# A change to a kernel

A Trainium2 kernel in Tile. Each change is traced through the code before it is run; then its result is given, and at the end why.

## The reference

~~~python
import jax, jax.numpy as jnp
from jax import lax
import numpy as np
D_MODEL = 2048
BATCH = 1
SEQ = 256
DEPTH = 2
CHUNK = 64
MIX_A = D_MODEL
MIX_B = D_MODEL
MIX = MIX_A + MIX_B
H_A = 8
DV_A = MIX_A // H_A
DK_A = DV_A // 2
QK_A = H_A * DK_A
H_B = 8
DB = MIX_B // H_B
CONV_W = 4
LRU_C = 8.0
EPS = 1e-6
SEG_SIZES = [2 * QK_A, MIX_A, MIX_A, MIX_A, H_A, H_A, MIX_B, MIX_B]
SPLIT_AT = [int(s) for s in np.cumsum(SEG_SIZES)[:-1]]
N_IN = int(sum(SEG_SIZES))
kernel_name = "hymba_style_mlstm_rglru_trunk"
def rms_norm(x, g):
    x32 = x.astype(jnp.float32)
    y = x32 * lax.rsqrt(jnp.mean(x32 * x32, axis=-1, keepdims=True) + EPS)
    return (y * g.astype(jnp.float32)).astype(x.dtype)
def causal_dwconv(x, w):
    c = x.shape[-1]
    return lax.conv_general_dilated(
        x, w[:, None, :].astype(x.dtype), window_strides=(1,), padding=[(CONV_W - 1, 0)],
        dimension_numbers=("NWC", "WIO", "NWC"), feature_group_count=c)
def mlstm_chunkwise(q, k, v, i_pre, log_f):
    b_, s_, h_, dk = q.shape
    dv = v.shape[-1]
    nc = s_ // CHUNK
    def chunks(t):
        return t.reshape(b_, nc, CHUNK, h_, t.shape[-1]).transpose(1, 0, 3, 2, 4)
    def gchunks(t):
        return t.reshape(b_, nc, CHUNK, h_).transpose(1, 0, 3, 2)
    causal = jnp.tril(jnp.ones((CHUNK, CHUNK), dtype=bool))
    def step(carry, xs):
        c_st, n_st, m_st = carry
        qc, kc, vc, ic, fc = xs
        bcum = jnp.cumsum(fc, axis=-1)
        dmat = jnp.where(causal, bcum[..., :, None] - bcum[..., None, :] + ic[..., None, :], -jnp.inf)
        inter = bcum + m_st[..., None]
        m_t = jnp.maximum(inter, jnp.max(dmat, axis=-1))
        w_inter = jnp.exp(inter - m_t)
        sc = jnp.einsum("bhtk,bhsk->bhts", qc, kc) * jnp.exp(dmat - m_t[..., None])
        num = jnp.einsum("bhts,bhsv->bhtv", sc, vc) + w_inter[..., None] * jnp.einsum("bhtk,bhkv->bhtv", qc, c_st)
        den = jnp.sum(sc, axis=-1) + w_inter * jnp.einsum("bhtk,bhk->bht", qc, n_st)
        hc = num / jnp.maximum(jnp.abs(den), jnp.exp(-m_t))[..., None]
        b_last = bcum[..., -1]
        g = b_last[..., None] - bcum + ic
        m_new = jnp.maximum(b_last + m_st, jnp.max(g, axis=-1))
        decay = jnp.exp(b_last + m_st - m_new)
        wk = jnp.exp(g - m_new[..., None])
        c_new = decay[..., None, None] * c_st + jnp.einsum("bhs,bhsk,bhsv->bhkv", wk, kc, vc)
        n_new = decay[..., None] * n_st + jnp.einsum("bhs,bhsk->bhk", wk, kc)
        return (c_new, n_new, m_new), hc
    init = (jnp.zeros((b_, h_, dk, dv), jnp.float32),
            jnp.zeros((b_, h_, dk), jnp.float32),
            jnp.zeros((b_, h_), jnp.float32))
    _, hs = lax.scan(step, init, (chunks(q), chunks(k), chunks(v), gchunks(i_pre), gchunks(log_f)))
    return hs.transpose(1, 0, 3, 2, 4).reshape(b_, s_, h_, dv)
def rg_lru(x, w_a, b_a, w_x, b_x, lam):
    b_, s_, _ = x.shape
    xh = x.reshape(b_, s_, H_B, DB)
    r = jax.nn.sigmoid(jnp.einsum("bshi,hij->bshj", xh, w_a.astype(jnp.float32)).reshape(b_, s_, MIX_B)
                       + b_a.astype(jnp.float32))
    i = jax.nn.sigmoid(jnp.einsum("bshi,hij->bshj", xh, w_x.astype(jnp.float32)).reshape(b_, s_, MIX_B)
                       + b_x.astype(jnp.float32))
    log_a = -LRU_C * r * jax.nn.softplus(-lam.astype(jnp.float32))
    a = jnp.exp(log_a)
    u = x * i * jnp.sqrt(-jnp.expm1(2.0 * log_a))
    def combine(left, right):
        a1, h1 = left
        a2, h2 = right
        return a1 * a2, a2 * h1 + h2
    _, h = lax.associative_scan(combine, (a, u), axis=1)
    return h
def hybrid_layer(x, norm_g, w_in, i_bias, f_bias, qk_conv, head_norm_g,
                 lru_conv_w, lru_conv_b, w_a, b_a, w_x, b_x, lam, w_out):
    b_, s_, _ = x.shape
    f32 = jnp.float32
    u = rms_norm(x, norm_g)
    p = u @ w_in
    qk, v, o, z_a, ig, fg, xb, z_b = jnp.split(p, SPLIT_AT, axis=-1)
    qk = jax.nn.silu(causal_dwconv(qk, qk_conv))
    q, k = jnp.split(qk, 2, axis=-1)
    q = q.reshape(b_, s_, H_A, DK_A).astype(f32)
    k = k.reshape(b_, s_, H_A, DK_A).astype(f32) * (DK_A ** -0.5)
    v = v.reshape(b_, s_, H_A, DV_A).astype(f32)
    i_pre = ig.astype(f32) + i_bias.astype(f32)
    log_f = jax.nn.log_sigmoid(fg.astype(f32) + f_bias.astype(f32))
    h = mlstm_chunkwise(q, k, v, i_pre, log_f)
    h = h * jax.nn.sigmoid(o.astype(f32)).reshape(b_, s_, H_A, DV_A)
    mu = jnp.mean(h, axis=-1, keepdims=True)
    var = jnp.mean(jnp.square(h - mu), axis=-1, keepdims=True)
    h = ((h - mu) * lax.rsqrt(var + EPS)).reshape(b_, s_, MIX_A) * head_norm_g.astype(f32)
    y_a = h.astype(x.dtype) * jax.nn.silu(z_a)
    xc = causal_dwconv(xb, lru_conv_w) + lru_conv_b
    y_b = rg_lru(xc.astype(f32), w_a, b_a, w_x, b_x, lam).astype(x.dtype) * jax.nn.silu(z_b)
    return x + jnp.concatenate([y_a, y_b], axis=-1) @ w_out
def setup_inputs(seed: int = 0) -> dict:
    key = jax.random.key(seed)
    ks = jax.random.split(key, 20)
    f32 = jnp.float32
    n = lambda k, shp: jax.random.normal(k, shp, f32)
    u_lam = jax.random.uniform(ks[13], (DEPTH, MIX_B), f32, 0.9, 0.999)
    s_lam = u_lam ** (1.0 / LRU_C)
    return {
        "x": n(ks[0], (BATCH, SEQ, D_MODEL)),
        "norm_g": 1.0 + 0.02 * n(ks[1], (DEPTH, D_MODEL)),
        "w_in": n(ks[2], (DEPTH, D_MODEL, N_IN)) * (D_MODEL ** -0.5),
        "i_bias": 0.1 * n(ks[3], (DEPTH, H_A)),
        "f_bias": jnp.linspace(3.0, 6.0, H_A, dtype=f32)[None, :] + 0.1 * n(ks[4], (DEPTH, H_A)),
        "qk_conv": n(ks[5], (DEPTH, CONV_W, 2 * QK_A)) * (CONV_W ** -0.5),
        "head_norm_g": 1.0 + 0.02 * n(ks[6], (DEPTH, MIX_A)),
        "lru_conv_w": n(ks[7], (DEPTH, CONV_W, MIX_B)) * (CONV_W ** -0.5),
        "lru_conv_b": 0.02 * n(ks[8], (DEPTH, MIX_B)),
        "w_a": n(ks[9], (DEPTH, H_B, DB, DB)) * (DB ** -0.5),
        "b_a": 0.02 * n(ks[10], (DEPTH, MIX_B)),
        "w_x": n(ks[11], (DEPTH, H_B, DB, DB)) * (DB ** -0.5),
        "b_x": 0.02 * n(ks[12], (DEPTH, MIX_B)),
        "lam": jnp.log(s_lam) - jnp.log1p(-s_lam),
        "w_out": n(ks[14], (DEPTH, MIX, D_MODEL)) * (MIX ** -0.5),
        "final_g": 1.0 + 0.02 * n(ks[15], (D_MODEL,)),
    }
def reference(x, norm_g, w_in, i_bias, f_bias, qk_conv, head_norm_g,
              lru_conv_w, lru_conv_b, w_a, b_a, w_x, b_x, lam, w_out, final_g):
    for l in range(DEPTH):
        x = hybrid_layer(x, norm_g[l], w_in[l], i_bias[l], f_bias[l], qk_conv[l], head_norm_g[l],
                         lru_conv_w[l], lru_conv_b[l], w_a[l], b_a[l], w_x[l], b_x[l], lam[l], w_out[l])
    return rms_norm(x, final_g)
_drawn_inputs = setup_inputs
def setup_inputs(seed=0):
    import zlib
    import numpy as np
    out = dict(_drawn_inputs(seed))
    spreads = {}
    factors = {'i_bias': 27.637, 'head_norm_g': 4.782, 'b_a': 64.0, 'b_x': 39.946, 'final_g': 7.561}
    for name, (base, spread) in spreads.items():
        noise = np.random.default_rng([zlib.crc32(name.encode()), seed]).standard_normal(out[name].shape)
        drawn = base * np.exp(spread * noise) if base else spread * noise
        out[name] = __import__('jax').numpy.asarray(drawn.astype(out[name].dtype))
    for name, factor in factors.items():
        out[name] = (out[name] * factor).astype(out[name].dtype)
    return out
~~~

## The kernel

This version passes the check below. Parts that the changes do not touch are left out, as marked.

~~~python
from collections import deque
from contextlib import ExitStack
import concourse.bass as bass
import concourse.tile as tile
from concourse import mybir
from concourse._compat import with_exitstack
F32 = mybir.dt.float32
F32R = mybir.dt.float32r
AF = mybir.ActivationFunctionType
ALU = mybir.AluOpType
AX = mybir.AxisListType
PSUM = bass.MemoryType.PSUM
P = 128
D = 2048
T = 256
KT = D // P
DEPTH = 2
NH = 8
NG = 4
EPS = 1e-6
DK_SCALE = 128.0 ** -0.5
C_QK, C_V, C_O, C_Z, C_XB, C_ZB = 0, 2048, 4096, 6144, 8208, 10256
O_NG, O_HG, O_QKW, O_LW, O_LB, O_BA, O_BX, O_LAM, NPAR = 0, 16, 32, 96, 160, 176, 192, 208, 224
AHEAD = 3
LANDING = 4
BORDER = 7
def _nunits(item):
    return {"in": 4, "out": 2, "gate": 1, "last": 8}[item[0]]
def _sequence():
    def units(item):
        return [(item, j) for j in range(_nunits(item))]
# ... lines 32 to 50 left out
def _plan():
    return list(dict.fromkeys(item for item, _ in _sequence()))
def _blocks():
    at, n = {}, 0
    for item in _plan():
        for j in range(_nunits(item)):
            at[item, j] = n
            n += 1
    return at
def _by_channel(l, kind, g):
    return (kind, g) == ("zb", NG - 1)
@with_exitstack
def tile_trunk(ctx, tc, x, xt, par, gw, gb, ws, final_g, out):
    nc = tc.nc
    V, S, G, PE = nc.vector, nc.scalar, nc.gpsimd, nc.tensor
    const = ctx.enter_context(tc.tile_pool(name="const", bufs=1))
    wraw = ctx.enter_context(tc.tile_pool(name="wraw", bufs=3))
    wsp = ctx.enter_context(tc.tile_pool(name="wsp", bufs=4))
    act = ctx.enter_context(tc.tile_pool(name="act", bufs=1))
    work = ctx.enter_context(tc.tile_pool(name="work", bufs=1))
    small = ctx.enter_context(tc.tile_pool(name="small", bufs=2))
    dram = ctx.enter_context(tc.tile_pool(name="dram", bufs=1, space=bass.MemoryType.DRAM))
    psum = ctx.enter_context(tc.tile_pool(name="psum", bufs=1, space=PSUM))
    st = {"nload": 0, "credit": 0.0, "nprep": 0, "pair": 0, "aux": 0}
    def aux(name):
        st["aux"] = 1 - st["aux"]
        return psum.tile([P, 512], F32, tag=f"aux{st['aux']}", name=name, bufs=2)
    def new_acc():
        st["pair"] = 1 - st["pair"]
        return psum.tile([P, 2, 512], F32, tag=f"acc{st['pair']}", name="acc")
    warm = const.tile([P, 1], F32, name="warm")
    V.memset(warm, 0.0)
    S.copy(out=warm, in_=warm)
    xd = [dram.tile([P, 2, 512], F32, name=f"x_d{c}") for c in range(4)]
    def new_x_acc():
        st["xa"] = act.tile([P, 2, D], F32, tag="xacc", name="x_acc")
    def load_x_acc():
        new_x_acc()
        for c in range(4):
            nc.sync.dma_start(out=st["xa"][:, :, 512 * c : 512 * c + 512], in_=xd[c])
    def store_x(c):
        S.dma_start(out=xd[c], in_=st["xa"][:, :, 512 * c : 512 * c + 512])
# ... lines 93 to 96 left out
    pars = const.tile([P, DEPTH, NPAR], F32, name="pars")
    S.dma_start(out=pars[:, 0, 0:16], in_=par[:, 0:16])
    S.dma_start(out=pars[:, 0, 16:NPAR], in_=par[:, 16:NPAR])
    S.dma_start(out=pars[:, 1, :], in_=par[:, NPAR : 2 * NPAR])
    XTAGS = ("sA", "sC", "sD", "sE")
    def load_xt(c, b):
        if b == 0:
            xT_parts.append(work.tile([P, 4, T], F32, tag=XTAGS[c], name=f"xp{c}"))
        k = 4 * c + 2 * b
        nc.sync.dma_start(out=xT_parts[c][:, 2 * b : 2 * b + 2, :], in_=xtv[:, k : k + 2, :])
    def load_x(c):
        if c == 0:
            nc.sync.dma_start(out=gbs, in_=gb.rearrange("h (l c) -> h l c", l=DEPTH))
            for l in range(DEPTH):
                nc.sync.dma_start(out=gwr[l], in_=gw[l])
            new_ss()
        cs = slice(512 * c, 512 * c + 512)
        nc.sync.dma_start(out=st["xa"][:, :, cs], in_=xv[:, :, cs])
    def use_x(c):
        square_sum(c)
        store_x(c)
        if c == 3:
            st["x_in"] = True
    gbs = const.tile([NH, DEPTH, 2], F32, name="gbs")
    gwr = [small.tile([P, KT, 16], F32, tag="gwr", name=f"gwr{l}") for l in range(DEPTH)]
    ones = const.tile([NH, 1], F32, name="ones")
    G.memset(ones, 1.0)
    epst = const.tile([P, 1], F32, name="epst")
    G.memset(epst, EPS)
    def tt_(o, a, b, op):
        return V.tensor_tensor(out=o, in0=a, in1=b, op=op)
    def stt(o, a, s, b, op0, op1):
        return V.scalar_tensor_tensor(out=o, in0=a, scalar=s, in1=b, op0=op0, op1=op1)
    def ts_(o, a, s1, op0, s2=None, op1=None):
        if s2 is None:
            return V.tensor_scalar(out=o, in0=a, scalar1=s1, scalar2=None, op0=op0)
        return V.tensor_scalar(out=o, in0=a, scalar1=s1, scalar2=s2, op0=op0, op1=op1)
    def log1p_exp_half(x_, tl):
        z = tl("z")
        stt(z, x_, -1.0, x_, ALU.mult, ALU.min)
        S.activation(out=z, in_=z, func=AF.Exp)
        d = tl("d")
        ts_(d, z, 2.0, ALU.add)
        V.reciprocal(out=d, in_=d)
        s = tl("s")
        tt_(s, z, d, ALU.mult)
        s2 = z
        tt_(s2, s, s, ALU.mult)
        p = d
        ts_(p, s2, 1.0 / 15, ALU.mult)
        for c in (13, 11, 9, 7, 5, 3):
            stt(p, p, 1.0 / c, s2, ALU.add, ALU.mult)
        stt(p, p, 1.0, s, ALU.add, ALU.mult)
        return p
    sp4 = const.tile([P, DEPTH, 16], F32, name="sp4")
    sp8 = const.tile([P, DEPTH, 16], F32, name="sp8")
    lam = pars[:, :, O_LAM : O_LAM + 16]
    def tl_lam(nm):
        return small.tile([P, DEPTH, 16], F32, tag=f"lam_{nm}", name=f"lam_{nm}", bufs=1)
    def lam_gen():
        ql = log1p_exp_half(lam, tl_lam)
        nl = tl_lam("n")
        ts_(nl, lam, -4.0, ALU.mult, 0.0, ALU.max)
        stt(sp4, ql, 8.0, nl, ALU.mult, ALU.add)
        ts_(sp8, sp4, -2.0, ALU.mult)
        yield 1.5
    def order(ins, prev):
        tc.add_manual_dep(ins.ins, prev.ins.name,
                          mybir.DependencyInfo(mybir.DependencyClass.NoSync, mybir.DependencyReason.DATA),
                          reason="an order of the program")
    def here(ins, after="wL"):
        order(ins, st[after])
    bg = deque()
    timed = []
    def pump(budget):
        st["credit"] = min(st["credit"] + budget, budget)
        i = 0
        while i < len(bg) and st["credit"] > 0:
            try:
                c = next(bg[i])
            except StopIteration:
                del bg[i]
                continue
            if c is None:
                break
            if c == "wait":
                i += 1
            else:
                st["credit"] -= c
    def require(key):
        i = 0
        while key not in st:
            i = step(i)
    def step(i):
        i %= len(bg)
        try:
            return i + 1 if next(bg[i]) == "wait" else 0
        except StopIteration:
            del bg[i]
            return 0
    def drain():
        i = 0
        while bg:
            i = step(i)
    halves = []
    seq, blocks = _sequence(), _blocks()
    def load_unit(hf):
        n = st["nload"]
        st["nload"] += 1
        item, j = hf["at"]
        raw = hf["box"]["raw"] = wraw.tile([P, 2048], F32, tag="raw", name="raw")
        if n < 4:
# ... lines 209 to 223 left out
    def add_unit(mms, before=None, after=None, paired=False, own=None):
        box = {}
        halves.append([dict(box=box, i=i, mm=mms[i], split=None, paired=paired, own=own and own[i],
                            before=before if i == 0 else None, after=after if i == 1 else None) for i in range(2)])
    def prepare(hf):
# ... lines 229 to 241 left out
        if hf["own"]:
            H, L = hf["own"]()
        else:
            H = wsp.tile([P, 2, 512], F32R, tag="H", name="wH")
            L = wsp.tile([P, 2, 512], F32R, tag="L", name="wL")
        for o in ((slice(0, 1), slice(1, 2)) if n == 0 else (slice(0, 2),)):
            st["wH"] = S.copy(out=H[:, o], in_=r[:, o])
            st["wL"] = tt_(L[:, o], r[:, o], H.bitcast(F32)[:, o], ALU.subtract)
        hf["split"] = (H.rearrange("p s n -> p (s n)"), L.rearrange("p s n -> p (s n)"))
# ... lines 251 to 267 left out
    def mm_b(acc, k0, first, last):
        def f(H, L):
            Hv = H.rearrange("p (k c) -> p k c", k=4)
            Lv = L.rearrange("p (k c) -> p k c", k=4)
            ps = acc()
            xs = st["x"]
            for W, part in ((Hv, 0), (Lv, 1)):
                for k in range(4):
                    moving = xs[:, k0 + k].rearrange("p a t -> p (a t)") if part == 0 else xs[:, k0 + k, 0, :]
                    for ct in range(2):
                        PE.matmul(ps[:, ct, T * part : 2 * T], W[:, k, P * ct : P * ct + P], moving,
                                  start=first and k == 0 and part == 0, stop=last and k == 3 and part == 1,
                                  skip_group_check=True)
        return f
    def chunk_in(l, kind, g, postfn, beforefn=None):
        def make_acc():
            box = {}
            def acc():
                if "t" not in box:
                    box["t"] = new_acc()
                return box["t"]
            return acc
# ... lines 290 to 303 left out
    def bc(ap2, n):
        return ap2.unsqueeze(1).to_broadcast([P, n, T])
    rb_d = [dram.tile([2, P], F32, name=f"rb_d{l}") for l in range(DEPTH)]
    def rms_stats(l):
        ss = st["ss"]
        ms = small.tile([P, 2], F32, tag="ms", name="ms")
        V.tensor_reduce(out=ms, in_=ss, axis=AX.X, op=ALU.add)
        rows = small.tile([P, 32], F32, tag="rstd", name="rstd")
        G.memset(rows, 0.0)
        rstd = rows[:, 0:2]
        S.activation(out=rstd, in_=ms, func=AF.Sqrt, bias=epst, scale=1.0 / D)
        V.reciprocal(out=rstd, in_=rstd)
        st["rstd", l] = rstd
        turned = small.tile([P, 32], F32, tag="rstdT", name="rstdT", bufs=1)
# ... lines 318 to 320 left out
    def rms_bcast(l):
        rb = small.tile([P, T], F32, tag="rb", name="rb", bufs=1)
        G.dma_start(out=rb, in_=rb_d[l].rearrange("t p -> (t p)").partition_broadcast(P))
        st["rb", l] = rb
    def new_ss():
        st["ss"] = small.tile([P, 2, 4], F32, tag="ss", name="ss", bufs=1)
    def square_sum(c):
        for t in range(2):
            junk = work.tile([P, 512], F32, tag="sF", name="junk")
            S.activation(out=junk, in_=st["xa"][:, t, 512 * c : 512 * c + 512], func=AF.Square,
                         accum_out=st["ss"][:, t, c : c + 1])
    def conv(x_, o, ct, wcol, l, bias):
        wv = pars[:, l, wcol : wcol + 4]
        if bias is None:
            S.activation(out=o[:, ct, :], in_=x_[:, ct, :], func=AF.Copy, scale=wv[:, 3:4])
        else:
            S.activation(out=o[:, ct, :], in_=x_[:, ct, :], func=AF.Identity, scale=wv[:, 3:4], bias=bias)
        for d in (1, 2, 3):
            stt(o[:, ct, d:T], x_[:, ct, 0 : T - d], wv[:, 3 - d : 4 - d], o[:, ct, d:T], ALU.mult, ALU.add)
    def new_tok():
        return work.tile([P, 4, 4, 2, 32], F32, tag="tok", name="tok")
    def by_block(tok, t):
        return tok[:, :, :, t, :].rearrange("p m c j -> p c m j")
    def to_channels(l, acc):
        require(("rstd", l))
        rstd = st["rstd", l]
        tok = new_tok()
        for t in range(2):
            S.activation(out=by_block(tok, t), in_=acc[:, t, :].rearrange("p (c m j) -> p c m j", c=4, m=4),
                         func=AF.Copy, scale=rstd[:, t : t + 1])
        return swapped(tok)
    def swapped(tok, blk=None):
        if blk is None:
            blk = work.tile([P, 4, 256], F32, tag="blk", name="blk")
        fr = work.tile([P, 4, 4, 2, 32], F32, tag="fr", name="fr", bufs=2)
        V.transpose(out=blk.rearrange("p m n -> p (m n)"), in_=tok.rearrange("p m c t j -> p (m c t j)"))
        moved = dram.tile([P, 4, 256], F32, tag="moved", name="moved", bufs=2)
        for a in range(4):
            nc.sync.dma_start(out=moved[:, a].rearrange("(m j) n -> j m n", m=4), in_=blk[32 * a : 32 * a + 32])
        G.dma_start(out=fr.rearrange("p a c t i -> p a (c t i)"), in_=moved)
        return fr
    def pieces(fr):
        return fr.rearrange("p a c t i -> p (c t) a i")
    def whole(t_):
        return t_.rearrange("p c (t a i) -> p (c t) a i", t=2, a=4)
    def split_channels(fr, scale, H, L):
        ch = new_tok().rearrange("p m c t j -> p m (c t j)")
        for ct in range(4):
            S.activation(out=ch[:, ct].rearrange("p (t a i) -> p t a i", t=2, a=4),
                         in_=fr[:, :, ct].rearrange("p a t i -> p t a i"), func=AF.Copy, scale=scale[:, ct : ct + 1])
        S.copy(out=H, in_=ch)
        tt_(L, ch, H.bitcast(F32), ALU.subtract)
    def joined(fr):
        ch = work.tile([P, 4, T], F32, tag="ch", name="ch")
        S.copy(out=whole(ch), in_=pieces(fr))
        return ch
    def evac_b(l, o, acc):
        require(("rb", l))
        S.copy(out=o, in_=acc[:, :, 0:T])
        tt_(o, o, acc[:, :, T : 2 * T], ALU.add)
        tt_(o, o, bc(st["rb", l], 2), ALU.mult)
        st["credit"] -= 1.2
    nG_d = [dram.tile([NH, T], F32, name=f"nG_d{l}") for l in range(DEPTH)]
    def gates(l):
        gr = gwr[l]
        st["gwp"] = []
        for i in range(2):
            gwp = act.tile([P, KT // 2, 104], F32R, tag=("yaH", "yaL")[i], name="gwp")
            G.memset(gwp.bitcast(F32), 0.0)
            kts = slice(8 * i, 8 * i + 8)
            for s in range(2):
                hs, ls = slice(32 * s, 32 * s + 8), slice(64 + 32 * s, 72 + 32 * s)
                S.copy(out=gwp[:, :, hs], in_=gr[:, kts, 8 * s : 8 * s + 8])
                tt_(gwp[:, :, ls], gr[:, kts, 8 * s : 8 * s + 8], gwp.bitcast(F32)[:, :, hs], ALU.subtract)
            st["gwp"].append(gwp)
    def gates_mm(l):
        ps = aux("ps_g")
        for kt in range(KT):
            m = PE.matmul(ps[0:104, :], st["gwp"][kt // 8][:, kt % 8, :], st["x"][:, kt].rearrange("p a t -> p (a t)"),
                          start=kt == 0, stop=kt == KT - 1)
            if kt == 0:
                order(m, st["mm"])
        st["ps_g"] = ps
    def gates_gen(l):
        ps, rb = st["ps_g"], st["rb", l]
        scs = work.tile([P, 8, T], F32, tag="xcs", name="scs")
        def sc(nm):
            return scs[0:NH, "ifzsd".index(nm), :]
        gi, x_ = sc("i"), sc("f")
        t_ = sc("z")
        here(tt_(x_, ps[32:40, T : 2 * T], rb[32:40, :], ALU.mult))
        tt_(gi, ps[32:40, 0:T], rb[32:40, :], ALU.mult)
        tt_(x_, x_, gi, ALU.add)
        tt_(t_, ps[96:104, 0:T], rb[96:104, :], ALU.mult)
        stt(x_, x_, gbs[:, l, 1:2], t_, ALU.add, ALU.add)
        t_ = sc("s")
        tt_(gi, ps[0:8, 0:T], rb[0:8, :], ALU.mult)
        for rows, half in ((slice(0, 8), slice(T, 2 * T)), (slice(64, 72), slice(0, T))):
            tt_(t_, ps[rows, half], rb[rows, :], ALU.mult)
            tt_(gi, gi, t_, ALU.add)
        yield 0.6
        q = log1p_exp_half(x_, sc)
        yield 4
        ts_(q, q, -2.0, ALU.mult)
        stt(x_, x_, 0.0, q, ALU.min, ALU.add)
        Fc = sc("z")
        V.tensor_tensor_scan(out=Fc, data0=ones.to_broadcast([NH, T]), data1=x_, initial=0.0, op0=ALU.mult, op1=ALU.add)
        sT = scs[0:64, 5, :]
        G.memset(sT, 0.0)
        stt(sT[0:8, :], gi, gbs[:, l, 0:1], Fc, ALU.add, ALU.subtract)
        Gm = sc("s")
        V.tensor_tensor_scan(out=Gm, data0=sT[0:8, :], data1=sT[0:8, :], initial=0.0, op0=ALU.max, op1=ALU.max)
        stt(sT[32:40, :], Fc, -1.0, Gm, ALU.mult, ALU.subtract)
        nG = sc("d")
        ts_(nG, Gm, -1.0, ALU.mult)
        nc.gpsimd.dma_start(out=nG_d[l], in_=nG)
        st["sT"], st["sb"] = sT, scs[0:64, 6, :]
        yield 3
    def gates_tr(l):
        sT = st["sT"]
        for _ in range(2):
            yield "wait"
        sb = st["sb"]
        V.transpose(out=sb, in_=sT)
        sv = sb.rearrange("p (t a i) -> p t a i", t=2, a=4)
        at = [small.tile([P, 2, NH], F32, tag=f"at{q_}", name=f"at{q_}", bufs=1) for q_ in range(2)]
        for q_ in range(2):
            for a in range(4):
                rows = slice(32 * a, 32 * a + 32)
                G.dma_start(out=at[q_][rows], in_=sv[32 * q_ : 32 * q_ + 32, :, a, 0:NH])
        yield 0.3
        for _ in range(LANDING + 2):
            yield "wait"
        here(S.activation(out=at[1], in_=at[1], func=AF.Exp), "wH")
        st["aT", l], st["em", l] = at
    def e_gen(l, g):
        nb = small.tile([P, 2, T], F32, tag="nb", name="nb", bufs=1)
        src = nG_d[l][2 * g : 2 * g + 2, :].rearrange("h t -> (h t)").partition_broadcast(P)
        nc.gpsimd.dma_start(out=nb.rearrange("p h t -> p (h t)"), in_=src)
        yield None
        yield None
        while ("aT", l) not in st:
            yield "wait"
        E = small.tile([P, 2, 384], F32, tag="E", name="E", bufs=1)
        aT = st["aT", l]
        for h in range(2):
            hd = 2 * g + h
            e = ts_(E[:, h, 0:256], nb[:, h, :], aT[:, 0, hd : hd + 1], ALU.add, 0.0, ALU.min)
            if h == 0:
                here(e)
            ts_(E[:, h, 256:384], nb[:, h, 128:256], aT[:, 1, hd : hd + 1], ALU.add, 0.0, ALU.min)
        yield 0.7
        S.activation(out=E, in_=E, func=AF.Exp)
        for h in range(2):
            for o in (0, 256):
                G.affine_select(out=E[:, h, o : o + 128], in_=E[:, h, o : o + 128], pattern=[[1, 128]],
                                compare_op=ALU.is_ge, fill=0.0, base=0, channel_multiplier=-1)
        st["E", l, g] = E
        yield 0.1
    def mm3(o, aH, aL, bH, bL, first=True, last=True):
        PE.matmul(o, aH, bH, start=first, stop=False)
        PE.matmul(o, aH, bL, start=False, stop=False)
        PE.matmul(o, aL, bH, start=False, stop=last)
    def o_post(l, g, acc):
        if g > 0:
            require(("lru", l, g - 1))
        so = work.tile([P, 2, 512], F32, tag="sA", name="so")
        require(("rstd", l))
        rstd = st["rstd", l]
        for t in range(2):
            S.activation(out=so[:, t, :], in_=acc[t], func=AF.Sigmoid, scale=rstd[:, t : t + 1])
        st["so", l, g] = so
    def v_post(l, g, acc):
        vH = work.tile([P, 2, 2, 258], F32R, tag="sB", name="vH")
        vL = work.tile([P, 2, 2, 258], F32R, tag="sF", name="vL")
        require(("rstd", l))
        rstd = st["rstd", l]
        G.memset(vH.bitcast(F32)[:, :, :, 256:258], 1.0)
        G.memset(vL.bitcast(F32)[:, :, :, 256:258], 0.0)
        for t in range(2):
            av = acc[t].rearrange("p (h c) -> p h c", h=2)
            S.activation(out=vH[:, t, :, 0:256], in_=av, func=AF.Copy, scale=rstd[:, t : t + 1])
            stt(vL[:, t, :, 0:256], av, rstd[:, t : t + 1], vH.bitcast(F32)[:, t, :, 0:256], ALU.mult, ALU.subtract)
        st["v", l, g] = (vH, vL)
    def qk_post(l, g, acc):
        bg.append(e_gen(l, g))
        fr = to_channels(l, acc)
        def gen():
            for _ in range(LANDING):
                yield "wait"
            ch = joined(fr)
            yield 0.3
            qc = work.tile([P, 4, T], F32, tag="c4", name="qc", bufs=2)
            sg = work.tile([P, 4, T], F32, tag="sC", name="qsg")
            for ct in range(4):
                conv(ch, qc, ct, O_QKW + 4 * (8 * (ct % 2) + 2 * g + ct // 2), l, None)
                yield 1.2
            S.activation(out=sg, in_=qc, func=AF.Sigmoid)
            tt_(qc, qc, sg, ALU.mult)
            yield 1.2
            q = work.tile([P, 4, 2, T], F32R, tag="qs", name="qks")
# ... lines 522 to 524 left out
            for _ in range(3):
                yield "wait"
            while ("E", l, g) not in st or ("v", l, g) not in st:
                yield "wait"
            E, em, so, (vH, vL) = st["E", l, g], st["em", l], st["so", l, g], st["v", l, g]
            Pt = work.tile([P, 2, 384], F32, tag="Pt", name="Pt")
            for h in range(2):
                for b in range(2):
                    n_ = T - P * b
                    ps, ss_, ts__ = aux("ps_S"), slice(P * b, P * b + P), slice(P * b, T)
                    both = ps[:, 0 : 2 * n_].rearrange("p (a t) -> p a t", a=2)
                    PE.matmul(both, q[:, 2 * h + 1, 0, ss_], q[:, 2 * h, :, ts__], start=True, stop=False,
                              skip_group_check=True)
                    PE.matmul(ps[:, 0:n_], q[:, 2 * h + 1, 1, ss_], q[:, 2 * h, 0, ts__], start=False, stop=True,
                              skip_group_check=True)
                    part = slice(T * b, T * b + n_)
                    stt(Pt[:, h, part], ps[:, n_ : 2 * n_], DK_SCALE, E[:, h, part], ALU.mult, ALU.mult)
                    stt(E[:, h, part], ps[:, 0:n_], DK_SCALE, E[:, h, part], ALU.mult, ALU.mult)
                tt_(Pt[:, h, :], Pt[:, h, :], E[:, h, :], ALU.add)
                yield 1.0
            PH = work.tile([P, 2, 384], F32R, tag="sD", name="PH")
            PL = work.tile([P, 2, 384], F32R, tag="sC", name="PL")
# ... lines 547 to 549 left out
            for _ in range(3):
                yield "wait"
            hh = work.tile([P, 2, 2, 256], F32, tag="sE", name="hh")
            mv = small.tile([P, 2, 2, 2], F32, tag="mv", name="mv", bufs=1)
            for h in range(2):
# ... lines 555 to 562 left out
                for t in range(2):
                    pn = pns[t]
                    dn = small.tile([P, 1], F32, tag="dn", name="dn")
                    stt(dn, pn[:, 256:257], -1.0, em[:, t, 2 * g + h : 2 * g + h + 1], ALU.mult, ALU.max)
                    tt_(dn, dn, pn[:, 256:257], ALU.max)
                    V.reciprocal(out=dn, in_=dn)
                    stt(hh[:, t, h, :], pn[:, 0:256], dn, so[:, t, 256 * h : 256 * h + 256], ALU.mult, ALU.mult)
                    bs = small.tile([P, 6], F32, tag="bs", name="bs")
# ... lines 571 to 573 left out
            sd = small.tile([P, 2, 2], F32, tag="sd", name="sd", bufs=1)
            S.activation(out=sd, in_=mv[:, :, :, 1], func=AF.Sqrt, bias=epst)
            V.reciprocal(out=sd, in_=sd)
            for hd in range(2):
                for t in range(2):
                    ts_(hh[:, t, hd, :], hh[:, t, hd, :], mv[:, t, hd, 0:1], ALU.subtract, sd[:, t, hd : hd + 1],
                        ALU.mult)
            st["hn", l, g] = hh
            yield 1.0
        bg.append(gen())
    def z_post(l, g, acc):
# ... lines 585 to 587 left out
        sz = work.tile([P, 2, 512], F32, tag="sC", name="sz")
        za = work.tile([P, 2, 512], F32, tag="sD", name="za")
        for t in range(2):
            S.activation(out=sz[:, t, :], in_=acc[:, t, :], func=AF.Sigmoid, scale=rstd[:, t : t + 1])
            stt(za[:, t, :], acc[:, t, :], rstd[:, t : t + 1], sz[:, t, :], ALU.mult, ALU.mult)
        yH = act.tile([P, 4, T], F32R, tag="yaH", name="yaH")
        yL = act.tile([P, 4, T], F32R, tag="yaL", name="yaL")
        st["ya", l, g] = (yH, yL)
        def gen():
            hh = st["hn", l, g]
            tok = new_tok()
            for t in range(2):
                tt_(by_block(tok, t), hh[:, t].rearrange("p h (c m j) -> p (h c) m j", c=2, m=4),
                    za[:, t, :].rearrange("p (c m j) -> p c m j", c=4, m=4), ALU.mult)
            st["hz", l, g] = True
            fr = swapped(tok)
            yield 2.6
            for _ in range(LANDING):
                yield "wait"
            split_channels(fr, pars[:, l, O_HG + 4 * g : O_HG + 4 * g + 4], yH, yL)
            yield 1.2
            st["yT", l, g] = True
        bg.append(gen())
    def xb_post(l, g, acc):
        fr = to_channels(l, acc)
        def gen():
            for _ in range(LANDING):
                yield "wait"
            ch = joined(fr)
            yield 0.3
            xc = work.tile([P, 4, T], F32, tag="c4", name="xc", bufs=2)
            xs = work.tile([P, 4, 2, T], F32R, tag="xcs", name="xcs")
# ... lines 620 to 630 left out
    def gate_half(l, g, which):
        def f(H, L):
# ... lines 633 to 635 left out
            o_t = work.tile([P, 4, T], F32, tag="sA" if which == 0 else "sB", name=f"gate{which}")
            for b in range(2):
                ps = aux("ps_gt")
                for j in range(2):
                    jl = slice(P * j, P * j + P)
                    o = ps[:, T * j : T * j + T]
                    for i in range(2):
                        ib = 2 * b + i
                        for W, a in ((Hv, 0), (Hv, 1), (Lv, 0)):
                            PE.matmul(o, W[:, ib, jl], xs[:, ib, a, :], start=j == 0 and i == 0 and W is Hv and a == 0,
                                      stop=i == 1 and W is Lv, skip_group_check=True)
                for j in range(2):
                    ct = 2 * b + j
                    off = (O_BA if which == 0 else O_BX) + 4 * g + ct
                    st["sig"] = S.activation(out=o_t[:, ct, :], in_=ps[:, T * j : T * j + T], func=AF.Sigmoid,
                                             bias=pars[:, l, off : off + 1])
            st["gate", which] = o_t
        return f
    def gate_post(l, g):
        def gen():
            xc, _ = st["xc", l, g]
            r, ig = st["gate", 0], st["gate", 1]
            Dt = work.tile([P, 4, T], F32, tag="sC", name="Dt")
            for ct in range(4):
                tix = 4 * g + ct
                e = S.activation(out=Dt[:, ct, :], in_=r[:, ct, :], func=AF.Exp, scale=sp8[:, l, tix : tix + 1])
                order(e, st["sig"])
                if ct % 2:
                    yield 0.7
            for ct in range(4):
                tix = 4 * g + ct
                S.activation(out=r[:, ct, :], in_=r[:, ct, :], func=AF.Tanh, scale=sp4[:, l, tix : tix + 1])
                if ct % 2:
                    yield 0.7
            a = work.tile([P, 4, T], F32, tag="sD", name="a")
            yield 0
            tt_(ig, ig, xc, ALU.mult)
            yield 1.1
            ts_(Dt, Dt, 0.5, ALU.mult, 0.5, ALU.add)
            yield 0.6
            stt(a, r, 1.0, Dt, ALU.add, ALU.mult)
            yield 1.1
            stt(Dt, a, 2.0, Dt, ALU.subtract, ALU.mult)
            yield 1.1
            S.activation(out=r, in_=r, func=AF.Sqrt, scale=4.0)
            ts_(a, Dt, -2.0, ALU.mult, -1.0, ALU.add)
            yield 0.6
            stt(ig, ig, -1.0, Dt, ALU.mult, ALU.mult)
# ... lines 684 to 686 left out
            for ct in range(4):
                V.tensor_tensor_scan(out=xc[:, ct, :], data0=a[:, ct, :], data1=ig[:, ct, :], initial=0.0,
                                     op0=ALU.mult, op1=ALU.add)
                yield 0.6
            st["lru", l, g] = True
        bg.append(gen())
    def zb_post(l, g, acc):
        fr = to_channels(l, acc)
        def gen():
            for _ in range(LANDING):
                yield "wait"
            while ("lru", l, g) not in st or ("hz", l, g) not in st:
                yield "wait"
            xc, _ = st["xc", l, g]
            sg = work.tile([P, 4, T], F32, tag="sE", name="zsg")
            zb = work.tile([P, 4, T], F32, tag="ch", name="zb")
            yH = act.tile([P, 4, T], F32R, tag="ybH", name="ybH")
            yL = act.tile([P, 4, T], F32R, tag="ybL", name="ybL")
            S.activation(out=whole(sg), in_=pieces(fr), func=AF.Sigmoid)
            tt_(whole(zb), whole(sg), pieces(fr), ALU.mult)
            yield 1.2
# ... lines 708 to 714 left out
            st["yb", l, g] = (yH, yL)
            st["ybT", l, g] = True
        bg.append(gen())
    def zb_post_c(l, g, acc, s_):
        if s_ == 0:
            require(("hz", l, g))
            st["zb", l, g] = work.tile([P, 4, T], F32, tag="sE", name="zb")
            yH = act.tile([P, 4, T], F32R, tag="ybH", name="ybH")
            yL = act.tile([P, 4, T], F32R, tag="ybL", name="ybL")
# ... lines 724 to 728 left out
        def gen():
            xc, _ = st["xc", l, g]
            sg = work.tile([P, 2, T], F32, tag="sF", name="zsg")
            S.activation(out=sg, in_=zb[:, sl_, :], func=AF.Sigmoid)
            tt_(sg, zb[:, sl_, :], sg, ALU.mult)
            yield 0.6
# ... lines 735 to 738 left out
            if s_ == 1:
                st["ybT", l, g] = True
            yield 0.6
        bg.append(gen())
    def split_xT(l, c, src, kts):
        for j, kt in enumerate(kts):
            ng = pars[:, l, O_NG + kt : O_NG + kt + 1]
            xn = st["x_n"]
            S.activation(out=xn[:, kt, 0, :], in_=src[:, j, :], func=AF.Copy, scale=ng)
            stt(xn[:, kt, 1, :], src[:, j, :], ng, xn.bitcast(F32)[:, kt, 0, :], ALU.mult, ALU.subtract)
    def new_xT():
        st["x_n"] = act.tile([P, KT, 2, T], F32R, tag="x", name="x_s")
    def gate_before(l, g):
        require(("xc", l, g))
        if g == NG - 1:
            load_x_acc()
    def out_chunk(l, g, c):
        box = {}
        def acc():
            if "t" not in box:
                box["t"] = new_acc()
            return box["t"]
        cs = slice(512 * c, 512 * c + 512)
        def postfn():
            ps = acc()
            if g < NG - 1:
                stage = act.tile([P, 2, 512], F32, tag="stage", name="stage")
                S.copy(out=stage, in_=ps)
                G.dma_start(out=xd[c], in_=stage, accum_op=ALU.add)
                return
            if c == 0:
# ... lines 770 to 772 left out
            if c % 2:
                two = work.tile([P, 2, 1024], F32, tag="qs", name="tokblk")
# ... lines 775 to 779 left out
            if c == 3:
                tt_(xs, xs, ps, ALU.add)
            for t in range(2):
                xt_ = x_acc[:, t, cs].rearrange("p (c m j) -> p c m j", c=4, m=4)
                if c == 3:
                    S.copy(out=by_block(tok, t), in_=xt_)
                else:
                    tt_(by_block(tok, t), xt_, ps[:, t, :].rearrange("p (c m j) -> p c m j", c=4, m=4), ALU.add)
            if c < 3:
                tt_(xs, xs, ps, ALU.add)
            fr = swapped(tok, blk)
            square_sum(c)
            store_x(c)
            def split():
                xn = st["x_n"][:, 4 * c : 4 * c + 4]
                split_channels(fr, pars[:, l + 1, O_NG + 4 * c : O_NG + 4 * c + 4], xn[:, :, 0, :], xn[:, :, 1, :])
                st["xT", l + 1, c] = True
            timed.append((st["n"] + BORDER, split))
        for half_src in range(2):
# ... lines 799 to 803 left out
    def layer_start(l):
        def before(u):
            if l > 0:
                st["x"] = st["x_n"]
                assert ("xT", l, u) in st
        return before
    def emit_in(l, kind, g):
        def first_gen(acc):
            while "x_in" not in st:
                yield None
            gates(l)
# ... lines 815 to 820 left out
            for _ in range(5 - 3 * l):
                yield None
            yield from gates_gen(l)
            if l == 0:
                yield from lam_gen()
            yield from gates_tr(l)
        posts = {"o": o_post, "v": v_post, "qk": qk_post, "xb": xb_post, "z": z_post,
                 "zb": zb_post_c if _by_channel(l, kind, g) else zb_post}
# ... lines 829 to 833 left out
    def last_out(l, g):
# ... lines 835 to 838 left out
        def load_fg():
            for i, tag in enumerate(("sA", "sC")):
                t_ = work.tile([P, 1024], F32, tag=tag, name=f"fg{i}")
                G.dma_start(out=t_, in_=final_g[1024 * i : 1024 * i + 1024].partition_broadcast(P))
                fg.append(t_)
        def acc(c, t):
            if (c, t) not in accs:
                if c < 2:
                    a = new_acc()
                    accs[c, 0], accs[c, 1] = a[:, 0, :], a[:, 1, :]
                else:
                    accs[c, t] = aux("acc_x")
            return accs[c, t]
        def products(o, kp, t, H, L, cs, start, stop):
            Hv = H.rearrange("p (k c) -> p k c", k=2)
            Lv = L.rearrange("p (k c) -> p k c", k=2)
            yH, yL = st["ya" if kp < 2 else "yb", l, g]
            tsl = slice(P * t, P * t + P)
            for k in range(2):
                kt = 2 * (kp % 2) + k
                PE.matmul(o, yH[:, kt, tsl], Hv[:, k, cs], start=start and k == 0, stop=False)
                PE.matmul(o, yH[:, kt, tsl], Lv[:, k, cs], start=False, stop=False)
                PE.matmul(o, yL[:, kt, tsl], Hv[:, k, cs], start=False, stop=stop and k == 1)
        def mms(kp, c, t, H, L):
            products(acc(c, t), kp, t, H, L, slice(0, 512), kp == 0, kp == (1 if (c, t) == (3, 1) else 3))
        def add(c, t, ps, at=0):
            xs = st["xa"][:, t, 512 * c + at : 512 * c + at + ps.shape[-1]]
            tt_(xs, xs, ps, ALU.add)
            return xs
        def square(xs, t, slot):
            junk = work.tile([P, 512], F32, tag="sF", name="junk")
            S.activation(out=junk[:, 0 : xs.shape[-1]], in_=xs, func=AF.Square,
                         accum_out=st["ssf"][:, t, slot : slot + 1])
        def add_in(c, t):
            xs = add(c, t, acc(c, t))
            square(xs, t, c)
            if c < 3:
                G.tensor_tensor(out=xs, in0=xs, in1=fg[c // 2][:, 512 * (c % 2) : 512 * (c % 2) + 512], op=ALU.mult)
        def last_columns():
            for b in range(2):
                cs = slice(256 * b, 256 * b + 256)
                ps = new_acc()[:, 0, 0:256]
                for kp in (2, 3):
                    products(ps, kp, 1, *kept[kp][3], cs, kp == 2, kp == 3)
                square(add(3, 1, ps, 256 * b), 1, 3 + b)
        def finish(t):
            ms = small.tile([P, 1], F32, tag="ms", name="ms")
            V.tensor_reduce(out=ms, in_=st["ssf"][:, t, 0 : 4 + t], axis=AX.X, op=ALU.add)
            rs = small.tile([P, 1], F32, tag="rs", name="rs")
            S.activation(out=rs, in_=ms, func=AF.Sqrt, bias=epst, scale=1.0 / D)
            V.reciprocal(out=rs, in_=rs)
            for c in (2, 0, 3, 1):
# ... lines 891 to 894 left out
                elif c == 2:
                    ts_(xs, xs, rs, ALU.mult)
                else:
                    S.activation(out=xs, in_=xs, func=AF.Copy, scale=rs)
                (S if (c, t) == (1, 1) else nc.sync).dma_start(out=ov[:, t, cs], in_=xs)
        def half_fn(kp, c):
            def f(H, L):
                if kp == 0 and c == 0:
                    st["ssf"] = small.tile([P, 2, 5], F32, tag="ssf", name="ssf", bufs=1)
# ... lines 904 to 913 left out
                if c == 0:
                    early = small.tile([P, 1], F32, tag="early", name="early", bufs=1)
                    S.activation(out=early, in_=st["ssf"][:, 0, 0:1], func=AF.Sqrt)
                if c == 3:
                    add(3, 1, acc(3, 1))
                    finish(0)
                    for c_ in range(3):
# ... lines 921 to 926 left out
        def own(c):
            def f():
                if c == 0:
                    st["own"] = act.tile([P, 4, 2, 2, 512], F32R, tag="x", name="w_own")
                return st["own"][:, c, 0], st["own"][:, c, 1]
            return f
# ... lines 933 to 938 left out
    for item in dict.fromkeys(i for i, _ in seq):
# ... lines 940 to 950 left out
        units[item] = halves
    order_ = [dict(hf, at=(item, j)) for item, j in seq for hf in units[item][j]]
    nprep = 0
    for n, hf in enumerate(order_):
        st["n"] = n
        while nprep < len(order_) and nprep <= n + AHEAD:
            while st["nload"] < len(order_) // 2 and st["nload"] <= (nprep + 5) // 2:
                load_unit(order_[2 * st["nload"]])
            prepare(order_[nprep])
# ... lines 960 to 964 left out
        if hf["after"]:
            hf["after"]()
        while timed and timed[0][0] <= n:
            timed.pop(0)[1]()
        pump(1.05 if len(bg) <= 2 else 2.6)
# ... lines 970 to 986 left out
    def out(l, g, c):
        for src in range(2):
            units.append([("w_out", l, (sl(2048 * src + 512 * g + 256 * i, 256), [sl(512 * c, 512)]))
                          for i in range(2)])
# ... lines 991 to 1005 left out
def _layout(i):
    import numpy as np
    f = {k: np.asarray(v) for k, v in i.items()}
    def cols(a):
        return a.reshape(DEPTH, KT, P).transpose(2, 0, 1)
    def taps(a):
        return a.reshape(DEPTH, 4, KT, P).transpose(3, 0, 2, 1).reshape(P, DEPTH, KT * 4)
    par = np.concatenate([cols(f["norm_g"]), cols(f["head_norm_g"]), taps(f["qk_conv"]), taps(f["lru_conv_w"]),
                          cols(f["lru_conv_b"]), cols(f["b_a"]), cols(f["b_x"]), cols(f["lam"])], axis=2)
    x = f["x"].reshape(T, D)
    gw = f["w_in"][:, :, 8192:8208].reshape(DEPTH, KT, P, 16).transpose(0, 2, 1, 3)
# ... lines 1017 to 1031 left out
def kernel(**inputs):
# ... lines 1033 to 1039 left out
    for name, a in _layout(inputs).items():
        a = _np.ascontiguousarray(a)
        arrays[f"in_{name}_dram"] = a
        args.append(nc.dram_tensor(f"in_{name}_dram", a.shape, _mybir.dt.from_np(a.dtype), kind="ExternalInput").ap())
    args.append(nc.dram_tensor("out_0_dram", (T, D), _mybir.dt.from_np(_np.dtype("float32")), kind="ExternalOutput").ap())
# ... lines 1045 to 1049 left out
~~~

## The check

Each version is built for the chip and then run in the instruction-level simulator with its race detector on. The run must end, and the outputs must be finite and agree with the reference within bounds. A version can fail by a data race, a semaphore race, a deadlock, NaN or inf, wrong values, a read of memory that it has not written, or a refusal by the build. The simulator fills memory that was never written with NaN and refuses most reads of bytes that still belong to an earlier tile. Tile gives a tile its slot at its first write; tiles of one tag take their slots in the order in which the code first writes them, while other ready work may be reordered; a deadlock over slots is found when the kernel is built.

## Change 1, to the kernel above

~~~diff
--- before.py
+++ after.py
@@ -131,22 +131,27 @@
         if s2 is None:
             return V.tensor_scalar(out=o, in0=a, scalar1=s1, scalar2=None, op0=op0)
         return V.tensor_scalar(out=o, in0=a, scalar1=s1, scalar2=s2, op0=op0, op1=op1)
-    def log1p_exp_half(x_, tl):
+    def log1p_exp_half(x_, tl, pause):
         z = tl("z")
         stt(z, x_, -1.0, x_, ALU.mult, ALU.min)
         S.activation(out=z, in_=z, func=AF.Exp)
+        yield pause
         d = tl("d")
         ts_(d, z, 2.0, ALU.add)
         V.reciprocal(out=d, in_=d)
         s = tl("s")
         tt_(s, z, d, ALU.mult)
+        yield pause
         s2 = z
         tt_(s2, s, s, ALU.mult)
         p = d
         ts_(p, s2, 1.0 / 15, ALU.mult)
         for c in (13, 11, 9, 7, 5, 3):
             stt(p, p, 1.0 / c, s2, ALU.add, ALU.mult)
+            if c in (13, 7):
+                yield pause
         stt(p, p, 1.0, s, ALU.add, ALU.mult)
+        yield pause
         return p
     sp4 = const.tile([P, DEPTH, 16], F32, name="sp4")
     sp8 = const.tile([P, DEPTH, 16], F32, name="sp8")
@@ -154,7 +159,7 @@
     def tl_lam(nm):
         return small.tile([P, DEPTH, 16], F32, tag=f"lam_{nm}", name=f"lam_{nm}", bufs=1)
     def lam_gen():
-        ql = log1p_exp_half(lam, tl_lam)
+        ql = yield from log1p_exp_half(lam, tl_lam, 0.2)
         nl = tl_lam("n")
         ts_(nl, lam, -4.0, ALU.mult, 0.0, ALU.max)
         stt(sp4, ql, 8.0, nl, ALU.mult, ALU.add)
@@ -419,13 +424,13 @@
             tt_(t_, ps[rows, half], rb[rows, :], ALU.mult)
             tt_(gi, gi, t_, ALU.add)
         yield 0.6
-        q = log1p_exp_half(x_, sc)
-        yield 4
+        q = yield from log1p_exp_half(x_, sc, "wait")
         ts_(q, q, -2.0, ALU.mult)
         stt(x_, x_, 0.0, q, ALU.min, ALU.add)
         Fc = sc("z")
         V.tensor_tensor_scan(out=Fc, data0=ones.to_broadcast([NH, T]), data1=x_, initial=0.0, op0=ALU.mult, op1=ALU.add)
         sT = scs[0:64, 5, :]
+        yield "wait"
         G.memset(sT, 0.0)
         stt(sT[0:8, :], gi, gbs[:, l, 0:1], Fc, ALU.add, ALU.subtract)
         Gm = sc("s")
@@ -435,11 +440,9 @@
         ts_(nG, Gm, -1.0, ALU.mult)
         nc.gpsimd.dma_start(out=nG_d[l], in_=nG)
         st["sT"], st["sb"] = sT, scs[0:64, 6, :]
-        yield 3
+        yield "wait"
     def gates_tr(l):
         sT = st["sT"]
-        for _ in range(2):
-            yield "wait"
         sb = st["sb"]
         V.transpose(out=sb, in_=sT)
         sv = sb.rearrange("p (t a i) -> p t a i", t=2, a=4)
@@ -449,9 +452,8 @@
                 rows = slice(32 * a, 32 * a + 32)
                 G.dma_start(out=at[q_][rows], in_=sv[32 * q_ : 32 * q_ + 32, :, a, 0:NH])
         yield 0.3
-        for _ in range(LANDING + 2):
+        for _ in range(LANDING + 1):
             yield "wait"
-        here(S.activation(out=at[1], in_=at[1], func=AF.Exp), "wH")
         st["aT", l], st["em", l] = at
     def e_gen(l, g):
         nb = small.tile([P, 2, T], F32, tag="nb", name="nb", bufs=1)
@@ -470,6 +472,8 @@
                 here(e)
             ts_(E[:, h, 256:384], nb[:, h, 128:256], aT[:, 1, hd : hd + 1], ALU.add, 0.0, ALU.min)
         yield 0.7
+        if g == 0:
+            S.activation(out=st["em", l], in_=st["em", l], func=AF.Exp)
         S.activation(out=E, in_=E, func=AF.Exp)
         for h in range(2):
             for o in (0, 256):
~~~

### Trace

**Step 1. The diff, hunk by hunk.**
- `log1p_exp_half` becomes a generator with a `pause`. It has five yields: after Exp, after `tt_(s, z, d...)`, at c=13, at c=7 and at the end. It touches z, d, s of `scs` or the `lam_*` tiles.
- `lam_gen` uses `yield from ... 0.2`. Tags are `lam_z`, `lam_d`, `lam_s`, `lam_n`.
- `gates_gen` uses `yield from ... "wait"`, drops `yield 4`, adds a "wait" before `G.memset(sT, 0.0)`, and turns `yield 3` into a "wait".
- `gates_tr` drops two waits, takes LANDING+1 = 5 instead of 6, and drops the Exp of `at[1]` with its `here`.
- `e_gen` gains an in-place Exp of `st["em", l]` when g == 0.

**Step 2. Does the generator still return its tile?** `return p` inside a generator gives its value to `yield from`, so `ql` and `q` are the `d` tiles as before. Both printed callers were changed. The lam pauses are the number 0.2, which `pump` subtracts, and the gate pauses are "wait", which `pump` answers with `i += 1`. `step` accepts both. This closes at those branches.

**Step 3. Is the arithmetic intact across the pauses?** For `scs`, the index string "ifzsd" gives z=2, s=3, d=4, with x_ at 1 and gi at 0. After Exp, d = z+2 and s = z/d. Then z becomes s², d becomes p, c runs 13, 11, 9, 7, 5, 3, and p is finished with s. Fc takes row 2 after s2 is dead, Gm takes row 3 after s is dead, and nG takes row 4 after `stt(x_, x_, 0.0, q...)` has read q. No statement moved relative to another inside this generator. Another generator can use these bytes only through a new tile of tag "xcs", and Tile holds that tile's first write until `scs` is released. The pauses are points in Python only, so the values hold.

**Step 4. Could an xcs tile of `xb_post` be traced in the middle and wedge the slot?** `xcs` is also the tag of `xs` in `xb_post`. If its first write is traced while `scs` is live, it waits for the last reader of `scs`, the DMAs from `sb`. Those depend on `V.transpose`, whose inputs come from this generator alone, not from `xs`. Tile may run other ready work meanwhile. The old version also left `scs` live through the waits of `gates_tr`. No printed edge closes a cycle.

**Step 5. The memset of sT.** `G.memset(sT, 0.0)` writes partitions 0..63 of row 5, all in SBUF, which GpSimd may write. Then `sT[0:8]` and `sT[32:40]` are written by VectorE, and `V.transpose(out=sb, in_=sT)` reads them. RAW and WAW dependences are recorded as traced, and the order of tracing is unchanged. Dropping two scheduling waits removes no semaphore.

**Step 6. The moved Exp: who writes `em`, and who reads it?** The bytes are `at[1]`, written by four DMAs covering partitions 0..127. `st["aT", l], st["em", l] = at` sets both names together. `e_gen` leaves `while ("aT", l) not in st` only after that, so `st["em", l]` exists at its Exp. The Exp is a ScalarE operation in place on an SBUF fp32 tile [128, 2, 8], which is legal. The reader is the `qk_post` gen, `em[:, t, 2 * g + h ...]`, reached only after `("E", l, g)` is in `st`, which `e_gen` sets after the Exp. For g=0 the order is direct.

**Step 7. For g > 0, could `em` be read raw, or the Exp be applied twice?** Only g == 0 does it, once for each l. `e_gen(l, 1)` is appended later and stands behind `e_gen(l, 0)` in `bg`. After `yield 0.7`, `pump` stays on the same generator or restarts at i=0, and `step` returns 0, so the earlier one finishes first if groups are emitted in ascending order. That order lies in `_sequence`, partly left out, but `o_post` requiring `("lru", l, g - 1)` supports it.

**Step 8. `here` dropped from the Exp.** `here` adds a NoSync edge only. The data edges DMA→Exp→`stt(dn...)` are tracked by Tile. Closed by `order`'s `DependencyClass.NoSync`.

**Step 9. Does a "wait" let `e_gen` read `nG_d` too early?** This is the sharpest change. Formerly `gates_gen` yielded only numbers before `nc.gpsimd.dma_start(out=nG_d[l], in_=nG)`. `pump` therefore never passed it to a generator behind it.

Now it yields "wait" six times first: five in the log and one before the memset. `e_gen`'s first statements read `nG_d[l]` without a test on any key. If `qk_post(l, 0)` appends `e_gen` during those six pumps, the read is traced ahead of the write and fetches unwritten DRAM.

**Step 10. Counting.** An "in" item has 4 units, so 8 halves and 8 pumps if items are not interleaved. After the Nones of `range(5 - 3 * l)` (5 for l=0, 2 for l=1), yields 0.6 and six waits take about six or seven pumps. So nG is traced roughly 12 pumps after those Nones begin for l=0 and about 9 for l=1. If `first_gen` starts with the first item's post, a third-item qk posts 16 pumps later and is safe. A second-item qk posts 8 pumps later and is exposed.

The old numbers also took several pumps: 0.6 then 4 at a budget of 1.05 reached nG after about five. The distance is thus a little longer than before. The test `("v", l, g) not in st` in the qk generator hints that v may follow qk in some group, which leans toward the exposed case. The order is in `_sequence`, and where `first_gen` enters `bg` is in `emit_in`. Both are partly left out, so the printed lines do not settle it.

**Step 11. `lam_gen` lateness.** `sp4` and `sp8` are read in `gate_post`. `lam_gen` now costs five times 0.2 plus 1.5 and follows `gates_gen`. The gate halves come after xb and `require(("xc", l, g))`, so tens of pumps separate them if xb follows o, v and qk. No failure follows from the visible lines.

**Step 12. Weighing.** Values, slots, engine rules and the moved Exp hold. The riskiest new access is `e_gen`'s DMA read of `nG_d[l]`. It is closed only by the distance between the gate chain and `qk_post(l, 0)`, because no line tests for it. If that distance is short, the first symptom would be a read of unwritten DRAM. No printed line establishes the failure, so the forecast leans to a pass with a real doubt.

Verdict before the run: it passes the check (chance of passing: 60 in 100).

### Result

The version produced NaN or inf.

~~~text
NonfiniteError: nG_d0_101 has 65536 nan elements, 100%
~~~

## Trying a fix

Step 9 found it: `e_gen(0, 0)` reads `nG_d[0]` before its write is traced. The 65536 elements of `nG_d0_101` are the broadcast into `nb`, 128 x 2 x 256, all unwritten. A key must order them; `gate_post` reading `sp8` and `sp4` untested is the same slip.

~~~diff
--- before.py
+++ after.py
@@ -165,4 +165,5 @@
         stt(sp4, ql, 8.0, nl, ALU.mult, ALU.add)
         ts_(sp8, sp4, -2.0, ALU.mult)
+        st["lam"] = True
         yield 1.5
     def order(ins, prev):
@@ -440,4 +441,5 @@
         ts_(nG, Gm, -1.0, ALU.mult)
         nc.gpsimd.dma_start(out=nG_d[l], in_=nG)
+        st["nG", l] = True
         st["sT"], st["sb"] = sT, scs[0:64, 6, :]
         yield "wait"
@@ -457,4 +459,6 @@
         st["aT", l], st["em", l] = at
     def e_gen(l, g):
+        while ("nG", l) not in st:
+            yield "wait"
         nb = small.tile([P, 2, T], F32, tag="nb", name="nb", bufs=1)
         src = nG_d[l][2 * g : 2 * g + 2, :].rearrange("h t -> (h t)").partition_broadcast(P)
@@ -660,4 +664,6 @@
             xc, _ = st["xc", l, g]
             r, ig = st["gate", 0], st["gate", 1]
+            while "lam" not in st:
+                yield "wait"
             Dt = work.tile([P, 4, T], F32, tag="sC", name="Dt")
             for ct in range(4):
~~~

The key appears only after the write of `nG_d[l]` is traced, so Tile sees a true read after write. `"wait"` lets both `pump` and `step` reach the producer, so no loop starves it. No tile is added. The remaining risk is a shifted tracing order of shared tags such as `sC` while `e_gen` waits, or a late `aT`, which the old loop already tolerated. A pass is likely. Chance of passing: 84 in 100.

The patched version passed the check.

The pass confirms that the key on `nG_d[l]` cures the fault: write, then read, in the trace, which Tile then tracks. The patched version was not run on a chip. The new pauses stay; while the key is missing, `e_gen` only yields `"wait"`. The `"lam"` key was not tested alone. No run showed `gate_post` overtaking `lam_gen`, so that hunk is a precaution, and whether it ever waits rests on left-out lines.

## Why change 1 failed

The rule comes from the code. `pump` and `step` pass an unfinished generator only when it yields `"wait"`; a number keeps `pump` on it, None stops `pump`, and either one sends `step` back to the front of `bg`. Before the change, that alone kept `e_gen` behind the write. A chip would be harmed too: the program itself copies stale DRAM bytes into `nb` and computes E from them. Layer 1 has the same shape; not run.

The trace in hindsight. Step 9 had the cause exactly: `e_gen` reads `nG_d[l]` "without a test on any key" and can now overtake the writer. Step 10 then softened it by counting pumps, saying the old version also took about five pumps, so the distance was only "a little longer". The count of about five holds on its own assumptions, but it does not measure the old safety. Before the change distance did not matter: with numbers and None only, neither `pump` nor `step` could get past `gates_gen` before its DMA, however late it was. This rests on `first_gen` standing ahead of `e_gen` in `bg` and yielding no `"wait"` before `gates_gen`; its append and some of its lines are left out, so both are inferred.

Pumps are also the wrong unit, since `require` and `drain` advance generators through `step` with no pump at all, and `qk_post` calls `to_channels`, which calls `require` (it steps only while `rstd` is missing), right after appending `e_gen`. Step 12 therefore called distance the thing that closes the access, when no printed line closes it: a guarantee had been removed. Step 11 measured `lam_gen` by distance as well; the patched version gives that read a key. The verdict should have followed step 9, with NaN as the symptom, because unwritten memory is filled with NaN.

To carry over. When a yield that holds a cooperative queue is changed to one that lets later generators run, check every generator behind it for reads and writes whose only protection was queue order and which test no key. Tile protects only the order in which accesses are traced.
